# A change to a kernel

A Trainium2 kernel in Tile for eight cores. Each change is traced through the code before it is run; then its result is given, and at the end why.

## The inputs

From the reference program:

~~~python
D_MODEL = 1024
BATCH = 1
SEQ = 256
DEPTH = 1
HEAD_DIM = 64
N_Q_HEADS = D_MODEL // HEAD_DIM
N_KV_HEADS = N_Q_HEADS // 4
Q_PER_KV = N_Q_HEADS // N_KV_HEADS
ATTN_WIDTH = N_Q_HEADS * HEAD_DIM
KV_WIDTH = N_KV_HEADS * HEAD_DIM
WINDOW = 128
ATTN_BLOCK = 128
ROPE_THETA = 10000.0
CONV_WIDTH = D_MODEL
CONV_KERNEL = 3
N_BRANCH = 2
IN_WIDTH = ATTN_WIDTH + 2 * KV_WIDTH + 3 * CONV_WIDTH + N_BRANCH * D_MODEL
N_EXPERTS = 32
TOP_K = 4
D_FF = D_MODEL
SWIGLU_LIMIT = 7.0
SWIGLU_ALPHA = 1.702
MOE_BLOCK = 128
RMS_EPS = 1e-5
kernel_name = "hybrid_swa_shortconv_moe_block"
_drawn_inputs = setup_float32
def setup_float32(seed: int = 0) -> dict:
    key = jax.random.key(0)
    ks = jax.random.split(key, 20)
    f32 = jnp.float32
    nrm = lambda k, shape, s: jax.random.normal(k, shape, f32) * s
    L = DEPTH
    return {
        "x": nrm(ks[0], (BATCH, SEQ, D_MODEL), 1.0),
        "g_mix": 1.0 + nrm(ks[1], (L, D_MODEL), 0.02),
        "w_in": nrm(ks[2], (L, D_MODEL, IN_WIDTH), D_MODEL ** -0.5),
        "b_in": nrm(ks[3], (L, IN_WIDTH), 0.02),
        "sinks": nrm(ks[4], (L, N_Q_HEADS), 0.5),
        "w_conv": nrm(ks[5], (L, CONV_KERNEL, CONV_WIDTH), CONV_KERNEL ** -0.5),
        "w_attn_o": nrm(ks[6], (L, ATTN_WIDTH, D_MODEL), ATTN_WIDTH ** -0.5),
        "w_conv_o": nrm(ks[7], (L, CONV_WIDTH, D_MODEL), CONV_WIDTH ** -0.5),
        "w_out": nrm(ks[8], (L, D_MODEL, D_MODEL), D_MODEL ** -0.5),
        "g_ffn": 1.0 + nrm(ks[9], (L, D_MODEL), 0.02),
        "w_router": nrm(ks[10], (L, D_MODEL, N_EXPERTS), D_MODEL ** -0.5),
        "b_router": nrm(ks[11], (L, N_EXPERTS), 0.01),
        "w_gate": nrm(ks[12], (L, N_EXPERTS, D_MODEL, D_FF), D_MODEL ** -0.5),
        "b_gate": nrm(ks[13], (L, N_EXPERTS, D_FF), 0.02),
        "w_up": nrm(ks[14], (L, N_EXPERTS, D_MODEL, D_FF), D_MODEL ** -0.5),
        "b_up": nrm(ks[15], (L, N_EXPERTS, D_FF), 0.02),
        "w_down": nrm(ks[16], (L, N_EXPERTS, D_FF, D_MODEL), D_FF ** -0.5),
        "b_down": nrm(ks[17], (L, N_EXPERTS, D_MODEL), 0.02),
        "g_final": 1.0 + nrm(ks[18], (D_MODEL,), 0.02),
    }
def setup_float32(seed=0):
    import zlib
    import numpy as np
    out = dict(_drawn_inputs(seed))
    spreads = {}
    factors = {'sinks': 4.911, 'b_gate': 6.776, 'b_up': 8.0, 'b_down': 6.53, 'g_final': 2.902}
    for name, (base, spread) in spreads.items():
        noise = np.random.default_rng([zlib.crc32(name.encode()), seed]).standard_normal(out[name].shape)
        drawn = base * np.exp(spread * noise) if base else spread * noise
        out[name] = __import__('jax').numpy.asarray(drawn.astype(out[name].dtype))
    for name, factor in factors.items():
        out[name] = (out[name] * factor).astype(out[name].dtype)
    return out
def setup_inputs():
    return {k: jnp.asarray(v).astype(jnp.bfloat16) for k, v in setup_float32(0).items()}
~~~

## The kernel

This version passes the check below. Parts that the changes do not touch are left out, as marked.

~~~python
import math
import ml_dtypes
import numpy as np
from concourse import bass, mybir
from concourse.replica_groups import get_hbm_peer
ALL = ("core_a", "core_b", "hbm")
SWAP = ("hbm", "core_a", "core_b")
GROUPS = [list(range(8))]
BF = mybir.dt.bfloat16
F32 = mybir.dt.float32
OP = mybir.AluOpType
ACT = mybir.ActivationFunctionType
AX = mybir.AxisListType
CAP = 64
MORE = 256 - CAP
NWARM = 13
NCH = 4
CW = 1024 // NCH
def input_shard_spec():
    return {
        "sinks": (None, ALL),
        "w_conv": (None, None, ALL),
# ... lines 23 to 26 left out
        "w_gate": (None, ALL, None, None),
        "b_gate": (None, ALL, None),
        "w_up": (None, ALL, None, None),
        "b_up": (None, ALL, None),
        "w_down": (None, ALL, None, None),
        "b_down": (None, ALL, None),
    }
def rope_tables():
    inv = 10000.0 ** (-np.arange(32, dtype=np.float32) / 32)
    ang = np.arange(256, dtype=np.float32)[None, :] * inv[:, None].astype(np.float32)
    return np.concatenate([np.cos(ang), np.sin(ang)], axis=1).astype(ml_dtypes.bfloat16)
def kernel(tc, ins, outs):
# ... lines 39 to 49 left out
    ):
        n_ps = [0]
        def psum(shape, dt=F32):
            n_ps[0] += 1
            return pp.tile(shape, dt, name=f"ps{n_ps[0]}", tag="ps")
        half_s = (pid_s % 2) * 4
        pair_s = pid_s // 2
        def slot(name, shape, dt, tag):
            return wp.tile(shape, dt, name=name, tag=tag)
# ... lines 59 to 64 left out
        x = ap.tile([128, 2, 512], BF, name="x", tag="x4")
# ... lines 66 to 68 left out
        mrk = cp.tile([1, 2], F32, name="mrk")
        def wseg(off, dst, n=256):
            nc.sync.dma_start(out=dst, in_=w_in[:, bass.ds(half_s, 4), bass.ds(off, n)])
            return dst
# ... lines 73 to 79 left out
        tab32 = cp.tile([32, 512], BF, name="tab32")
# ... lines 81 to 83 left out
        wcb = wseg(pair_s * 256 + 1536, s1[:, 1])
        wga = wseg(pair_s * 256 + 4608, s2[:, 0])
        wgc = wseg(pair_s * 256 + 5632, s2[:, 1])
        wou = wp.tile([128, 8, 128], BF, name="wou")
        nc.sync.dma_start(out=wou[:], in_=ins["w_out"][0].rearrange("(p o) f -> p o f", p=128))
        snk = cp.tile([1, 2], BF, name="snk")
        nc.sync.dma_start(out=snk[:], in_=ins["sinks"][0].unsqueeze(0))
        wc3 = cp.tile([3, 128], BF, name="wc3")
        nc.sync.dma_start(out=wc3[:], in_=ins["w_conv"][0])
        one = cp.tile([128, 128], F32, name="one")
        nc.vector.memset(one[:], 1.0)
        mhalf = cp.tile([128, 2], F32, name="mhalf")
        nc.vector.memset(mhalf[:], -0.5)
        onesb = cp.tile([128, 256], BF, name="onesb")
        nc.vector.memset(onesb[:], 1.0)
        zero = cp.tile([128, 128], F32, name="zero")
        nc.vector.memset(zero[:], 0.0)
        warm = cp.tile([128, 512], BF, name="warm")
        nc.vector.memset(warm[:], 0.0)
        atl = cp.tile([128, 2], F32, name="atl")
        nc.scalar.activation(atl[:], mhalf[:], ACT.Exp)
        ident = cp.tile([128, 128], BF, name="ident")
        nc.gpsimd.affine_select(ident[:], one[:], pattern=[[-1, 128]], compare_op=OP.is_equal, fill=0.0, base=0, channel_multiplier=1)
        mask = cp.tile([128, 2, 128], BF, name="mask")
        nc.gpsimd.affine_select(mask[:, 0, :], zero[:], pattern=[[1, 128]], compare_op=OP.is_ge, fill=-1e9, base=-1, channel_multiplier=-1)
        nc.gpsimd.affine_select(mask[:, 1, :], zero[:], pattern=[[-1, 128]], compare_op=OP.is_ge, fill=-1e9, base=0, channel_multiplier=1)
        ltri = cp.tile([128, 128], BF, name="ltri")
        nc.gpsimd.affine_select(ltri[:], one[:], pattern=[[1, 128]], compare_op=OP.is_ge, fill=0.0, base=-1, channel_multiplier=-1)
        iot = cp.tile([128, CAP], F32, name="iot")
        nc.gpsimd.iota(iot[:], pattern=[[1, CAP]], base=0, channel_multiplier=0, allow_small_or_imprecise_dtypes=True)
        i32c = cp.tile([128, 32], F32, name="i32c")
        last_iota = nc.gpsimd.iota(i32c[:], pattern=[[1, 32]], base=0, channel_multiplier=0, allow_small_or_imprecise_dtypes=True)
        for st in ("e0", "e1", "e2", "c", "o"):
            tc.hold_ready_signals(GROUPS, last_iota.ins, stream=st)
        def keep_warm(n, after=()):
            pw_ = psum([128, 512])
            for _ in range(n):
                w_ = nc.tensor.matmul(pw_[:], warm[:, 0:128], warm[:], start=True, stop=True)
                for i in after:
                    tc.add_manual_dep(w_.ins, i.ins.name, sync, reason="keep warm")
        keep_warm(NWARM)
        snd = slot("snd", [128, 7, 256], BF, "w_up33")
        rcv = slot("rcv", [128, 7, 256], BF, "w_up32")
        def send(name, dst, src):
            with tc.collective(replica_groups=GROUPS, shared_outs=[dst], sems=1, stream=name) as cc:
                for arm in tc.SwitchCoreId([mybir.EngineType.Pool], n=128):
                    p = get_hbm_peer(arm.pa)
                    cc.remote_dma(dst, src, remote_sem=cc.sems[0], pid=p.peer_pid, routing_id=p.peer_routing_id, dma_engine_mask=p.peer_dma_mask)
                cc.wait_inc(cc.sems[0], bin(p.peer_dma_mask).count("1"), acquire=[dst])
        ss1 = ap.tile([128, 2], F32, name="ss1")
        junk = slot("junk", [128, 512], BF, "w_gate22")
        junkv = slot("junkv", [128, 512], BF, "w_gate23")
        nc.vector.scalar_tensor_tensor(junk[:], x[:, 0, :], 1.0, x[:, 0, :], OP.mult, OP.mult, accum_out=ss1[:, 0:1])
        nc.vector.scalar_tensor_tensor(junkv[:], x[:, 1, :], 1.0, x[:, 1, :], OP.mult, OP.mult, accum_out=ss1[:, 1:2])
        pid_g = nc.gpsimd.partition_id()
        brow = cp.tile([6, 128], BF, name="brow")
        bkv = cp.tile([1, 2, 64], BF, name="bkv")
        with tc.issue_after(last_iota.ins):
            nc.gpsimd.dma_start(out=brow[0:1, :], in_=b_in[:, bass.ds(pid_g * 128, 128)])
            nc.gpsimd.dma_start(
                out=brow[1:6, :],
                in_=b_in[:, 1536:].rearrange("a (s f) -> (a s) f", f=1024)[:, bass.ds(pid_g * 128, 128)],
            )
            nc.gpsimd.dma_start(
                out=bkv[:], in_=b_in[:, 1024:1536].rearrange("a (j f) -> a j f", j=2)[:, :, bass.ds((pid_g // 2) * 64, 64)]
            )
        ssp = ap.tile([128, 2], F32, name="ssp")
        send("e0", ssp[:], ss1[:])
        ms1 = ap.tile([128, 2], F32, name="ms1")
        rs1 = ap.tile([128, 2], F32, name="rs1")
        nc.vector.tensor_tensor(ms1[:], ssp[:], ss1[:], OP.add)
        nc.vector.tensor_scalar(ms1[:], ms1[:], 1.0 / 1024.0, 1e-5, OP.mult, OP.add)
        pw1 = nc.gpsimd.tensor_tensor(rs1[:], ms1[:], mhalf[:], OP.pow)
        half_v = (pid_v % 2) * 4
        psgt = psum([128, 8])
        for o in range(8):
            nc.tensor.matmul(psgt[:, o : o + 1], gr[0:1, o * 128 : (o + 1) * 128], onesb[0:1, 0:1], start=True, stop=True)
        gTf = cp.tile([128, 4], F32, name="gTf")
        nc.vector.tensor_copy(gTf[:], psgt[:, bass.ds(half_v, 4)])
        hT = slot("hT", [128, 4, 256], BF, "w_up31")
        xT = psum([128, 2, 4, 128], BF)
        for t in range(2):
            for o in range(4):
                nc.tensor.transpose(xT[:, t, o, :], x[:, t, o * 128 : (o + 1) * 128], ident[:])
        nc.vector.tensor_tensor(hT[:, :, 0:128], xT[:, 0], gTf[:].unsqueeze(2).to_broadcast([128, 4, 128]), OP.mult)
        for o in range(4):
            nc.scalar.activation(hT[:, o, 128:256], xT[:, 1, o], ACT.Copy, scale=gTf[:, o : o + 1])
        stream = []
        small = []
        nosync = mybir.DependencyInfo(mybir.DependencyClass.NoSync, mybir.DependencyReason.DATA)
        def bulk(t, src, after=(), split_last=False):
            n = src.shape[1] // 2
            parts = [slice(0, n), slice(n, 2 * n)]
            if split_last:
                cuts = [0, 2, 4, 5, 6, 8]
                parts = [slice(a, b) for a, b in zip(cuts, cuts[1:])]
            for part in parts:
                d = nc.sync.dma_start(out=t[:, part], in_=src[:, part])
                if part.start % n:
                    continue
                for w in after:
                    tc.add_manual_dep(d.ins, w.ins.name, nosync, reason="slot order")
                if len(stream) >= 4:
                    tc.add_manual_dep(d.ins, stream[-4].ins.name, sync, reason="pace")
                stream.append(d)
                if len(stream) % 2 and len(stream) > 4 and small:
                    dst, src2 = small.pop(0)
                    nc.sync.dma_start(out=dst, in_=src2)
        wg, wu, wd = {}, {}, {}
        def load_gate_up(e, nm, dst, after=()):
            src = ins[nm][0, e].rearrange("(p o) f -> p o f", p=128)
            for h in range(4):
                t = slot(f"{nm}{e}{h}", [128, 2, 1024], BF, f"{nm}{e}{h}")
                bulk(t, src[:, 2 * h : 2 * h + 2, :], after)
                dst[e, h] = t
        def load_down(c):
            for e in range(4):
                t = slot(f"w_down{e}{c}", [128, 8, CW], BF, f"{('w_gate', 'w_up')[c % 2]}{c // 2}{e}")
                src = ins["w_down"][0, e].rearrange("(f p) d -> p f d", p=128)[:, :, c * CW : (c + 1) * CW]
                bulk(t, src, split_last=(c == NCH - 1 and e == 3))
                wd[e, c] = t
        gfw = cp.tile([1, 1024], BF, name="gfw")
        gfo = cp.tile([1, 128], BF, name="gfo")
        wr = cp.tile([128, 32], BF, name="wr")
        brt = cp.tile([16, 32], BF, name="brt")
        bgr = cp.tile([32, 2, 128], BF, name="bgr")
        bdn = cp.tile([4, 1024], BF, name="bdn")
        gfr = cp.tile([1, 1024], BF, name="gfr")
        small += [
            (gfw[:], ins["g_ffn"][:]),
            (gfo[:], ins["g_ffn"][:, bass.ds((pid_s % 2) * 512 + pair_s * 128, 128)]),
            (wr[:], ins["w_router"][0]),
            (brt[:], ins["b_router"][0].partition_broadcast(16)),
            (bgr[:, 0, :], ins["b_gate"][0].rearrange("e (f m) -> (e f) m", m=128)),
            (bgr[:, 1, :], ins["b_up"][0].rearrange("e (f m) -> (e f) m", m=128)),
            (bdn[:], ins["b_down"][0]),
            (gfr[:], ins["g_final"][:].unsqueeze(0)),
        ]
        for e in range(2):
            load_gate_up(e, "w_gate", wg)
            load_gate_up(e, "w_up", wu)
        def exchange(name, every, mine, **pat):
            with tc.collective(replica_groups=GROUPS, shared_outs=[every], sems=1, stream=name) as cc:
                (recv,) = cc.sems
                inc = cc.remote_dma_broadcast_einops(every, mine, remote_sem=recv, **pat)
                cc.wait_inc(recv, inc, acquire=[every])
        pid_t = nc.tensor.partition_id()
        own_t = (pid_t % 2) * 128
        peer_t = 128 - own_t
        nc.vector.tensor_copy(s3[:, :, 0:64], wk0)
        selkk = cp.tile([64, 128], BF, name="selkk")
        for j in range(2):
            nc.vector.tensor_copy(selkk[:, 64 * j : 64 * j + 64], ident[0:64, 0:64])
        def peer_part(w, dyn=True):
            ps = psum([128, 256])
            for o in range(4):
                nc.tensor.matmul(ps[:], w[:, o, bass.ds(peer_t, 128)] if dyn else w[:, o, :], hT[:, o, :], start=(o == 0), stop=(o == 3))
            return ps
        hS = slot("hS", [128, 4, 256], BF, "w_gate20")
        def send_part(k, ps):
            if k in (2, 4):
                nc.vector.tensor_copy(snd[:, k, :], ps[:])
            else:
                nc.scalar.activation(snd[:, k, :], ps[:], ACT.Copy)
        send_part(0, peer_part(wq))
        send_part(1, peer_part(s3[:, :, 64:192], dyn=False))
        send("e1", rcv[:, 0:2], snd[:, 0:2])
        for k, w in enumerate((wcc, wcx, wcb)):
            send_part(2 + k, peer_part(w))
        dg = slot("dg", [128, 2, 128], F32, "w_gate22")
        psr = psum([128, 2, 128])
        for t in range(2):
            nc.vector.tensor_scalar(dg[:, t, :], ident[:], rs1[:, t : t + 1], None, OP.mult)
            nc.tensor.matmul(psr[:, t, :], one[:], dg[:, t, :], start=True, stop=True)
        rsb = slot("rsb", [128, 256], F32, "w_up23")
        nc.scalar.activation(rsb[:], psr[:].rearrange("p t k -> p (t k)"), ACT.Copy)
        for k, w in enumerate((wga, wgc)):
            send_part(5 + k, peer_part(w))
        sel4 = cp.tile([32, 4, 32], BF, name="sel4")
        nc.vector.tensor_copy(sel4[:], ident[0:32, 0:32].unsqueeze(1).to_broadcast([32, 4, 32]))
        pst0 = psum([128, 512])
        nc.tensor.matmul(pst0[:], sel4[:].rearrange("p a b -> p (a b)"), tab32[:], start=True, stop=True)
        tab = cp.tile([128, 512], BF, name="tab")
        nc.scalar.activation(tab[:], pst0[:], ACT.Copy)
        cos, sin = tab[:, 0:256], tab[:, 256:512]
        send("e2", rcv[:, 2:7], snd[:, 2:7])
        for o in range(4):
            nc.vector.scalar_tensor_tensor(
                hS[:, o, :].rearrange("p (t k) -> p t k", t=2), xT[:, :, o], gTf[:, o : o + 1], rsb[:].rearrange("p (t k) -> p t k", t=2), OP.mult, OP.mult
            )
        nc.vector.tensor_tensor(rcv[:, 0:2], rcv[:, 0:2], rsb[:].unsqueeze(1).to_broadcast([128, 2, 256]), OP.mult)
        for k in range(2, 7):
            nc.gpsimd.tensor_tensor(rcv[:, k, :], rcv[:, k, :], rsb[:], OP.mult)
        mark = nc.gpsimd.memset(mrk[:], 0.0)
        tc.keep_in_program_order(mark)
        for st in ("mg", "lg", "x2", "pk", "rn"):
            tc.hold_ready_signals(GROUPS, mark.ins, stream=st)
        psb0 = psum([128, 8], BF)
        nc.tensor.transpose(psb0[:, 0:6], brow[:], ident[0:6, 0:6])
        psb1 = psum([128, 1])
        for j in range(2):
            nc.tensor.matmul(psb1[64 * j : 64 * j + 64, :], bkv[0:1, 0, :], onesb[0:1, 0:1], start=True, stop=True)
        bc = cp.tile([128, 7], F32, name="bc")
        nc.vector.tensor_copy(bc[:, 0:1], psb0[:, 0:1])
        nc.vector.tensor_copy(bc[:, 2:7], psb0[:, 1:6])
        nc.vector.tensor_copy(bc[:, 1:2], psb1[:])
        bch = cp.tile([128, 2], F32, name="bch")
        nc.vector.tensor_scalar(bch[:], bc[:, 5:7], 0.5, None, OP.mult)
        def proj(w, k):
            ps = psum([128, 256])
            for o in range(4):
                nc.tensor.matmul(ps[:], w[:, o, bass.ds(own_t, 128)], hS[:, o, :], start=(o == 0), stop=False)
            nc.tensor.matmul(ps[:], ident[:], rcv[:, k, :], start=False, stop=True)
            return ps
        def proj_k():
            ps = psum([128, 256])
            for o in range(4):
                nc.tensor.matmul(ps[:], s3[:, o, 0:128], hS[:, o, :], start=(o == 0), stop=False)
            nc.tensor.matmul(ps[:], selkk[:], rcv[0:64, 1, :], start=False, stop=True)
            return ps
        rot = cp.tile([128, 2, 2, 32], BF, name="rot")
        idv = ident[:].rearrange("p (h j d) -> p h j d", h=2, j=2)
        nc.vector.tensor_scalar(rot[:, :, 0, :], idv[:, :, 1, :], -1.0, None, OP.mult)
        nc.vector.tensor_copy(rot[:, :, 1, :], idv[:, :, 0, :])
        rot = rot[:].rearrange("p h j d -> p (h j d)")
        qk = []
        qkp = slot("qkp", [128, 4, 256], BF, "w_gate21")
        rpp = slot("rpp", [128, 4, 256], F32, "w_gate22")
        for j in range(2):
            ps = proj_k() if j else proj(wq, 0)
            raw, r = qkp[:, 2 * j], qkp[:, 2 * j + 1]
            a, b = rpp[:, 2 * j], rpp[:, 2 * j + 1]
            nc.scalar.activation(raw, ps[:], ACT.Identity, bias=bc[:, j : j + 1])
            pr = psum([128, 256])
            nc.tensor.matmul(pr[:], rot, raw, start=True, stop=True)
            nc.vector.scalar_tensor_tensor(a, ps[:], bc[:, j : j + 1], cos, OP.add, OP.mult)
            nc.vector.tensor_tensor(b, pr[:], sin, OP.mult)
            nc.vector.tensor_tensor(r, a, b, OP.add)
            qk.append(r)
        qT, kT = qk
        v = ap.tile([128, 2, 64], BF, name="v")
        psv = psum([128, 2, 64])
        for t in range(2):
            tt = slice(t * 128, (t + 1) * 128)
            for o in range(4):
                nc.tensor.matmul(psv[:, t, :], hS[:, o, tt], s3[:, o, 128:192], start=(o == 0), stop=False)
            nc.tensor.matmul(psv[:, t, :], rcv[64:128, 1, tt], ident[64:128, 64:128], start=False, stop=False)
            nc.tensor.matmul(psv[:, t, :], onesb[0:1, 0:128], bkv[0:1, 1, :], start=False, stop=True)
        nc.scalar.activation(v[:], psv[:], ACT.Copy)
        pw = psum([128, 4], BF)
        nc.tensor.transpose(pw[:, 0:3], wc3[:], ident[0:3, 0:3])
        wcv = cp.tile([128, 3], F32, name="wcv")
        nc.vector.tensor_copy(wcv[:], pw[:, 0:3])
        sk = cp.tile([128, 2], F32, name="sk")
        psk = psum([128, 2])
        nc.tensor.matmul(psk[:], onesb[0:1, 0:128], snk[:], start=True, stop=True)
        nc.vector.tensor_copy(sk[:], psk[:])
        cvp = slot("cvp", [128, 4, 256], F32, "w_up21")
        cc_sb = cvp[:, 0]
        psc = proj(wcc, 2)
        nc.scalar.activation(cc_sb, psc[:], ACT.Identity, bias=bc[:, 3:4])
        sc = []
        mx = ap.tile([128, 2, 2], F32, name="mx")
        for h in range(2):
            s = psum([128, 3, 128])
            pb = slice(64 * h, 64 * h + 64)
            nc.tensor.matmul(s[:, 0, :], ident[:], mask[:, 1, :], start=True, stop=False)
            nc.tensor.matmul(s[:, 0, :], qT[pb, 0:128], kT[pb, 0:128], start=False, stop=True)
            nc.tensor.matmul(s[:, 1:3, :], ident[:], mask[:], start=True, stop=False)
            nc.tensor.matmul(s[:, 1:3, :], qT[pb, 128:256], kT[pb, :], start=False, stop=True)
            nc.vector.tensor_reduce(mx[:, h, 0:1], s[:, 0, :], axis=AX.X, op=OP.max)
            nc.vector.tensor_reduce(mx[:, h, 1:2], s[:, 1:3, :], axis=AX.XY, op=OP.max)
            sc.append(s)
        m = ap.tile([128, 2, 2], F32, name="m")
        skb = sk[:].unsqueeze(2).to_broadcast([128, 2, 2])
        nc.vector.scalar_tensor_tensor(m[:], mx[:], 0.125, skb, OP.mult, OP.max)
        nm_ = ap.tile([128, 2, 2], F32, name="nm")
        nc.vector.tensor_scalar(nm_[:], m[:], -1.0, None, OP.mult)
        esd = ap.tile([128, 2, 2], F32, name="esd")
        nc.vector.tensor_tensor(esd[:], skb, m[:], OP.subtract)
        den = ap.tile([128, 2, 2], F32, name="den")
        pr_ = slot("probs", [128, 2, 3, 128], BF, "w_gate23")
        for h in range(2):
            nc.scalar.activation(pr_[:, h, 0, :], sc[h][:, 0, :], ACT.Exp, bias=nm_[:, h, 0:1], scale=0.125, accum_out=den[:, h, 0:1])
            nc.scalar.activation(pr_[:, h, 1:3, :], sc[h][:, 1:3, :], ACT.Exp, bias=nm_[:, h, 1:2], scale=0.125, accum_out=den[:, h, 1:2])
        es = ap.tile([128, 2, 2], F32, name="es")
        nc.scalar.activation(es[:], esd[:], ACT.Exp)
        dn2 = ap.tile([128, 2, 2], F32, name="dn2")
        nc.vector.tensor_tensor(dn2[:], den[:], es[:], OP.add)
        rd = ap.tile([128, 2, 2], F32, name="rd")
        nc.vector.reciprocal(rd[:], dn2[:])
        psx = proj(wcx, 3)
        u = slot("u", [128, 258], F32, "w_up22")
        nc.gpsimd.memset(u[:, 0:2], 0.0)
        nc.vector.scalar_tensor_tensor(u[:, 2:258], psx[:], bc[:, 4:5], cc_sb, OP.add, OP.mult)
        y1 = cvp[:, 1]
        nc.vector.tensor_scalar(y1, u[:, 0:256], wcv[:, 0:1], None, OP.mult)
        y2 = cvp[:, 2]
        nc.vector.scalar_tensor_tensor(y2, u[:, 1:257], wcv[:, 1:2], y1, OP.mult, OP.add)
        y3 = cvp[:, 3]
        nc.vector.scalar_tensor_tensor(y3, u[:, 2:258], wcv[:, 2:3], y2, OP.mult, OP.add)
        psb = proj(wcb, 4)
        oc = ap.tile([128, 2, 256], BF, name="oc")
        oc_w = [nc.vector.scalar_tensor_tensor(oc[:, 1, :], psb[:], bc[:, 2:3], y3, OP.add, OP.mult)]
        co_all = ap.tile([128, 2, 8, 256], BF, name="co_all", tag="big8")
        c_all, o_all = co_all[:, 0], co_all[:, 1]
        exchange("c", c_all, oc[:, 1, :], repeat="R (a o) t -> S (R a) o t", sizes={"o": 8})
        pT = slot("pT", [128, 2, 3, 128], BF, "w_up20")
        po = psum([128, 256])
        for h in range(2):
            nc.vector.tensor_scalar(pr_[:, h, 0, :], pr_[:, h, 0, :], rd[:, h, 0:1], None, OP.mult)
            nc.vector.tensor_scalar(pr_[:, h, 1:3, :], pr_[:, h, 1:3, :], rd[:, h, 1:2], None, OP.mult)
            pt = psum([128, 3, 128], BF)
            for j in range(3):
                nc.tensor.transpose(pt[:, j, :], pr_[:, h, j, :], ident[:])
            if h == 0:
                nc.vector.tensor_copy(pT[:, h], pt[:])
            else:
                nc.scalar.activation(pT[:, h], pt[:], ACT.Copy)
            ob = slice(64 * h, 64 * h + 64)
            nc.tensor.matmul(po[ob, 0:128], v[:, 0, :], pT[:, h, 0, :], start=True, stop=True)
            nc.tensor.matmul(po[ob, 128:256], v[:, 0, :], pT[:, h, 1, :], start=True, stop=False)
            nc.tensor.matmul(po[ob, 128:256], v[:, 1, :], pT[:, h, 2, :], start=False, stop=True)
        oc_w.append(nc.scalar.activation(oc[:, 0, :], po[:], ACT.Copy))
        exchange("o", o_all, oc[:, 0, :], repeat="R (a o) t -> S (R a) o t", sizes={"o": 8})
        tg = []
        for k, w in ((0, wga), (1, wgc)):
            ps = proj(w, 5 + k)
            t = ap.tile([128, 256], F32, name=f"tg{k}")
            oc_w.append(nc.scalar.activation(t[:], ps[:], ACT.Tanh, scale=0.5, bias=bch[:, k : k + 1]))
            tg.append(t)
        atl3 = cp.tile([128, 1], F32, name="atl3")
        nc.scalar.activation(atl3[:], tg[1][:, 0:1], ACT.Copy)
        nc.scalar.activation(atl3[:], one[:, 0:1], ACT.Sqrt)
        load_gate_up(2, "w_gate", wg, oc_w)
        load_gate_up(2, "w_up", wu)
        load_gate_up(3, "w_gate", wg)
        sel16f = cp.tile([128, 16], F32, name="sel16f")
        nc.vector.tensor_reduce(sel16f[:], ident[:].rearrange("k (r a) -> k a r", a=16), axis=AX.X, op=OP.add)
        sel32 = cp.tile([128, 32], BF, name="sel32")
        nc.vector.memset(sel32[:], 0.0)
        nc.vector.tensor_copy(sel32[:, 0:16], sel16f[:])
        selx = cp.tile([128, 16], BF, name="selx")
        nc.vector.tensor_copy(selx[:], ident[:, bass.ds(pid_v * 16, 16)])
        iown = cp.tile([128, 4], F32, name="iown")
        nc.vector.tensor_copy(iown[:], i32c[:, bass.ds(pid_v * 4, 4)])
        xs = ap.tile([128, 2, 128], BF, name="xs")
        nc.vector.tensor_copy(xs[:], x[:, :, bass.ds((pid_v // 2) * 128, 128)])
        psx0 = psum([128, 2, 128], BF)
        for t in range(2):
            nc.tensor.transpose(psx0[:, t, :], xs[:, t, :], ident[:])
        xsT = ap.tile([128, 256], BF, name="xsT")
        nc.vector.tensor_copy(xsT[:], psx0[:].rearrange("p t k -> p (t k)"))
        gfTf = cp.tile([128, 8], F32, name="gfTf")
        psgf = psum([128, 9])
        for o in range(8):
            nc.tensor.matmul(psgf[:, o : o + 1], gfw[0:1, o::8], onesb[0:1, 0:1], start=True, stop=True)
        nc.tensor.matmul(psgf[:, 8:9], gfo[:], onesb[0:1, 0:1], start=True, stop=True)
        nc.vector.tensor_copy(gfTf[:], psgf[:, 0:8])
        gfof = cp.tile([128, 1], F32, name="gfof")
        nc.vector.tensor_copy(gfof[:], psgf[:, 8:9])
        wrg = cp.tile([128, 32], F32, name="wrg")
        nc.vector.tensor_scalar(wrg[:], wr[:], gfof[:, 0:1], None, OP.mult)
        gfin = cp.tile([128, 1024], BF, name="gfin")
        for k in range(2):
            psg0 = psum([128, 512])
            nc.tensor.matmul(psg0[:], onesb[0:1, 0:128], gfr[:, k * 512 : (k + 1) * 512], start=True, stop=True)
            nc.vector.tensor_copy(gfin[:, k * 512 : (k + 1) * 512], psg0[:])
        psbg = psum([128, 2, 32], BF)
        for k in range(2):
            nc.tensor.transpose(psbg[:, k, :], bgr[:, k, :], ident[0:32, 0:32])
        bgu = cp.tile([128, 2, 32], F32, name="bgu")
        nc.vector.tensor_copy(bgu, psbg[:])
        mm = []
        for k, w, src in ((1, wco, c_all), (0, wao, o_all)):
            ps = psum([128, 256])
            for r in range(8):
                py_w = [nc.tensor.matmul(ps[:], w[:, r, :], src[:, r, :], start=(r == 0), stop=(r == 7))]
            ma = ap.tile([128, 256], F32, name=f"ma{k}")
            nc.vector.scalar_tensor_tensor(ma[:], tg[k][:], 1.0, ps[:], OP.add, OP.mult)
            mm.append(ma)
        mg = ap.tile([128, 256], BF, name="mg")
        nc.vector.tensor_tensor(mg[:], mm[0][:], mm[1][:], OP.add)
        mg_all = ap.tile([128, 8, 256], BF, name="mg_all", tag="big4")
        exchange("mg", mg_all[:], mg[:], repeat="R (a o) t -> S (R a) o t", sizes={"o": 8})
        psd = psum([128, 256])
        for r in range(8):
            nc.tensor.matmul(psd[:], wou[:, r, :], mg_all[:, r, :], start=(r == 0), stop=(r == 7))
        x2T = ap.tile([128, 256], F32, name="x2T")
        nc.vector.scalar_tensor_tensor(x2T[:], psd[:], 0.5, xsT[:], OP.mult, OP.add)
        sq = ap.tile([128, 256], F32, name="sq")
        nc.scalar.activation(sq[:], x2T[:], ACT.Square)
        psl = psum([128, 2, 33])
        for t in range(2):
            ts = slice(t * 128, (t + 1) * 128)
            nc.tensor.matmul(psl[:, t, 0:32], x2T[:, ts], wrg[:], start=True, stop=True)
            nc.tensor.matmul(psl[:, t, 32:33], sq[:, ts], one[:, 0:1], start=True, stop=True)
        lgp = ap.tile([128, 2, 33], F32, name="lgp")
        nc.vector.tensor_copy(lgp[:], psl[:])
        lgg = ap.tile([128, 2, 33], F32, name="lgg")
        exchange("lg", lgg[:], lgp[:], rearrange="R (S a) t f -> S (R a) t f")
        x2b = ap.tile([128, 256], BF, name="x2b")
        nc.vector.tensor_copy(x2b[:], x2T[:])
        ps2 = psum([128, 2, 128], BF)
        for t in range(2):
            nc.tensor.transpose(ps2[:, t, :], x2b[:, t * 128 : (t + 1) * 128], ident[:])
        x2n = ap.tile([128, 2, 128], BF, name="x2n")
        nc.scalar.activation(x2n[:], ps2[:], ACT.Copy)
        x2r = slot("x2r", [128, 2, 8, 128], BF, "w_up33")
        exchange("x2", x2r[:], x2n[:], repeat="R p t f -> S p t R f")
        lgr = psum([16, 2, 33])
        nc.tensor.matmul(lgr[:], sel16f[:], lgg[:], start=True, stop=True)
        ms2 = ap.tile([16, 2], F32, name="ms2")
        raw_i = nc.vector.tensor_scalar(ms2[:], lgr[:, :, 32], 1.0 / 1024.0, 1e-5, OP.mult, OP.add)
        keep_warm(8, after=[raw_i])
        pk = ap.tile([16, 2, 9], F32, name="pk")
        sd2 = ap.tile([16, 2], F32, name="sd2")
        nc.scalar.activation(sd2[:], ms2[:], ACT.Sqrt)
        nc.vector.reciprocal(pk[:, :, 8], sd2[:])
        nc.scalar.activation(atl3[0:16, :], sd2[:, 0:1], ACT.Exp)
        lg = ap.tile([16, 2, 32], F32, name="lg")
        mx8 = ap.tile([16, 2, 8], F32, name="mx8")
        ix8 = ap.tile([16, 2, 8], mybir.dt.uint32, name="ix8")
        for t in range(2):
            nc.vector.scalar_tensor_tensor(lg[:, t, :], lgr[:, t, 0:32], pk[:, t, 8:9], brt[:], OP.mult, OP.add)
            nc.vector.max(mx8[:, t, :], lg[:, t, :])
            nc.vector.max_index(ix8[:, t, :], mx8[:, t, :], lg[:, t, :])
        nc.vector.tensor_copy(pk[:, :, 0:4], mx8[:, :, 0:4])
        nc.vector.tensor_copy(pk[:, :, 4:8], ix8[:, :, 0:4])
        pka = ap.tile([128, 2, 9], F32, name="pka")
        exchange("pk", pka[:], pk[:], repeat="R a t f -> S (R a) t f")
        x2a = ap.tile([128, 2, 1024], BF, name="x2a")
        for h in range(2):
            x2_w = nc.vector.tensor_copy(
                x2a[:].rearrange("p t (h b f) -> p t h b f", h=2, b=4)[:, :, h], x2r[:].rearrange("p t (b h) f -> p t h b f", h=2)[:, :, h]
            )
        ix8f = pka[:, :, 4:8]
        hit = ap.tile([128, 2, 4, 4], F32, name="hit")
        hit_i = nc.vector.tensor_tensor(
            hit[:], iown[:].unsqueeze(1).unsqueeze(3).to_broadcast([128, 2, 4, 4]), ix8f.unsqueeze(2).to_broadcast([128, 2, 4, 4]), OP.is_equal
        )
        tc.add_manual_dep(hit_i.ins, x2_w.ins.name, nosync, reason="order")
        selo = ap.tile([128, 2, 4], F32, name="selo")
        nc.vector.tensor_reduce(selo[:], hit[:], axis=AX.X, op=OP.add)
        selb = ap.tile([128, 2, 4], BF, name="selb")
        nc.vector.tensor_copy(selb[:], selo[:])
        psn = psum([1, 4])
        for t in range(2):
            nc.tensor.matmul(psn[:], onesb[:, 0:1], selb[:, t, :], start=(t == 0), stop=(t == 1))
        nmax = ap.tile([1, 1], F32, name="nmax")
        nc.vector.tensor_reduce(nmax[:], psn[:], axis=AX.X, op=OP.max)
        nint = ap.tile([1, 1], mybir.dt.int32, name="nint")
        nc.vector.tensor_copy(nint[:], nmax[:])
        count = nc.values_load(nint[0:1, 0:1], min_val=0, max_val=256)
        ed = ap.tile([128, 2, 4], F32, name="ed")
        raw_i = nc.vector.tensor_tensor(ed[:], pka[:, :, 0:4], pka[:, :, 0:1].to_broadcast([128, 2, 4]), OP.subtract)
        ew = ap.tile([128, 2, 4], F32, name="ew")
        nc.scalar.activation(ew[:], ed[:], ACT.Exp)
        pps = psum([128, 2, 4])
        nc.tensor.matmul(pps[:, 0, :], ltri[:], selb[:, 0, :], start=True, stop=True)
        nc.tensor.matmul(pps[:, 1, :], onesb[:, 0:128], selb[:, 0, :], start=True, stop=False)
        nc.tensor.matmul(pps[:, 1, :], ltri[:], selb[:, 1, :], start=False, stop=True)
        keep_warm(4)
        off = ap.tile([128, 2, 4], F32, name="off")
        nc.vector.tensor_scalar(off[:], selo[:], -1024.0, 1024.0, OP.mult, OP.add)
        pos = ap.tile([128, 2, 4], F32, name="pos")
        nc.vector.tensor_tensor(pos[:], pps[:], off[:], OP.add)
        oh = ap.tile([128, 2, 4, CAP], BF, name="oh")
        pg = ap.tile([128, 2, 4, CAP], BF, name="pg")
        for t in range(2):
            nc.vector.tensor_tensor(
                oh[:, t], iot[:].unsqueeze(1).to_broadcast([128, 4, CAP]), pos[:, t, :].unsqueeze(2).to_broadcast([128, 4, CAP]), OP.is_equal
            )
            nc.vector.tensor_scalar(pg[:, t], oh[:, t], pka[:, t, 8:9], None, OP.mult)
        hg = ap.tile([128, 8, 4 * CAP], BF, name="hg", tag="big4")
        for o2 in range(4):
            ps = psum([128, 2, 4 * CAP])
            for k in range(2):
                for t in range(2):
                    nc.tensor.matmul(ps[:, k, :], x2a[:, t, 2 * o2 + k :: 8], pg[:, t].rearrange("p e s -> p (e s)"), start=(t == 0), stop=(t == 1))
            if o2 % 2:
                for k in range(2):
                    nc.scalar.activation(hg[:, 2 * o2 + k, :], ps[:, k, :], ACT.Copy, scale=gfTf[:, 2 * o2 + k : 2 * o2 + k + 1])
            else:
                nc.vector.tensor_tensor(
                    hg[:, 2 * o2 : 2 * o2 + 2, :], ps[:], gfTf[:, 2 * o2 : 2 * o2 + 2].unsqueeze(2).to_broadcast([128, 2, 4 * CAP]), OP.mult
                )
        sw = ap.tile([128, 2], F32, name="sw")
        nc.vector.tensor_reduce(sw[:], ew[:], axis=AX.X, op=OP.add)
        rsw = ap.tile([128, 2], F32, name="rsw")
        nc.vector.reciprocal(rsw[:], sw[:])
        tw = ap.tile([128, 2, 4], F32, name="tw")
        nc.vector.tensor_tensor(tw[:], ew[:], rsw[:].unsqueeze(2).to_broadcast([128, 2, 4]), OP.mult)
        hw = ap.tile([128, 2, 4, 4], F32, name="hw")
        nc.vector.tensor_tensor(hw[:], hit[:], tw[:].unsqueeze(2).to_broadcast([128, 2, 4, 4]), OP.mult)
        ownw = ap.tile([128, 2, 4], F32, name="ownw")
        nc.vector.tensor_reduce(ownw[:], hw[:], axis=AX.X, op=OP.add)
        ownb = ap.tile([128, 2, 4], BF, name="ownb")
        nc.vector.tensor_copy(ownb[:], ownw[:])
        ownh = ap.tile([128, 2, 4], F32, name="ownh")
        nc.vector.tensor_scalar(ownh[:], ownw[:], 0.5, None, OP.mult)
        pwt = ap.tile([128, 2, 4, CAP], BF, name="pwt")
        for t in range(2):
            nc.vector.tensor_tensor(pwt[:, t], oh[:, t], ownh[:, t, :].unsqueeze(2).to_broadcast([128, 4, CAP]), OP.mult)
        pc = ap.tile([128, 2, 256], BF, name="pc")
        pst = psum([128, 2, 2, 128], BF)
        for g in range(2):
            for t in range(2):
                nc.tensor.transpose(pst[:, g, t, :], pwt[:, t, 2 * g : 2 * g + 2, :].rearrange("p e s -> p (e s)"), ident[:])
        nc.scalar.activation(pc[:].rearrange("p g t -> p (g t)"), pst[:].rearrange("p g t k -> p (g t k)"), ACT.Copy)
        psw = psum([4, 2, 128], BF)
        for t in range(2):
            nc.tensor.transpose(psw[:, t, :], ownb[:, t, :], ident[:])
        wT = ap.tile([4, 256], BF, name="wT")
        nc.scalar.activation(wT[:], psw[:].rearrange("p t k -> p (t k)"), ACT.Copy)
        load_gate_up(3, "w_up", wu, py_w)
        yx = ap.tile([128, 2, 1024], BF, name="yx")
        with tc.issue_after(mark.ins):
            nc.gpsimd.memset(yx[:], 0.0)
        wdx = ap.tile([128, 8, CW], BF, name="wdx", tag="x4")
        fbt = ap.tile([128, 4096], BF, name="fbt", tag="big8")
# ... lines 605 to 607 left out
        hgx = ap.tile([128, 8, MORE], BF, name="hgx")
        tmx = ap.tile([128, 4, MORE], F32, name="tmx")
        pcx = ap.tile([128, 2, 256], BF, name="pcx")
        ybx = ap.tile([128, 2, CW], BF, name="ybx")
        posx = ap.tile([128, 2], F32, name="posx")
        with tc.If(count > CAP, label="more"):
            with tc.For_i(0, 4, 1, hint_engines=()) as e:
# ... lines 615 to 630 left out
                for t in range(2):
                    nc.vector.tensor_scalar(pgx[:, t, :], ohx[:, t, :], posx[:, t : t + 1], None, OP.mult)
                    ps = psum([128, 2, 128], BF)
                    nc.tensor.transpose(ps[:, 0, :], pgx[:, t, 0:128], ident[:])
                    nc.tensor.transpose(ps[0 : MORE - 128, 1, :], pgx[:, t, 128:MORE], ident[:])
                    nc.vector.tensor_copy(pcx[:, 0, t * 128 : (t + 1) * 128], ps[:, 0, :])
                    nc.vector.tensor_copy(pcx[0 : MORE - 128, 1, t * 128 : (t + 1) * 128], ps[0 : MORE - 128, 1, :])
                with tc.For_i(0, 8, 1, hint_engines=()) as f:
                    pgu = []
                    for k, nm in enumerate(("w_gate", "w_up")):
# ... lines 641 to 647 left out
                        pgu.append(ps)
                    nc.vector.tensor_copy(posx[:], bgu[:, :, bass.ds(e * 8 + f, 1)].rearrange("p t o -> p (t o)"))
                    nc.vector.tensor_scalar(tmx[:, 0, :], pgu[0][:], posx[:, 0:1], 7.0, OP.add, OP.min)
                    nc.scalar.activation(tmx[:, 1, :], tmx[:, 0, :], ACT.Tanh, scale=0.5 * 1.702)
# ... lines 652 to 672 left out
        ewp = ap.tile([128, 4, 8, CAP], F32, name="ewp", tag="big8")
        for e in range(4):
            psg = []
            for dst in (wg, wu):
# ... lines 677 to 686 left out
                psg.append(ps)
            bb = [bgu[:, k, e * 8 : (e + 1) * 8].unsqueeze(2).to_broadcast([128, 8, CAP]) for k in range(2)]
            g1 = ewp[:, 0]
            nc.vector.tensor_tensor(g1, psg[0][:], bb[0], OP.add)
# ... lines 691 to 698 left out
            a = ap.tile([128, 8, CAP], BF, name=f"aT{e}")
# ... lines 700 to 704 left out
        atl2 = cp.tile([128, 1], F32, name="atl2")
        nc.scalar.activation(atl2[:], aT[3][:, 0, 0:1], ACT.Copy)
        nc.scalar.activation(atl2[:], one[:, 0:1], ACT.Sqrt)
        ssf = ap.tile([64, 3], F32, name="ssf")
        ss3 = ap.tile([64, 1], F32, name="ss3")
        msl = ap.tile([64, 1], F32, name="msl")
        rsl = ap.tile([64, 1], F32, name="rsl")
        rs3 = ap.tile([128, 2], F32, name="rs3")
        HEAD = (NCH - 1) * CW
# ... lines 714 to 718 left out
        atr = ap.tile([128, 3, 128], BF, name="atr")
        adT = ap.tile([128, 3, 256], BF, name="adT")
        dsel = cp.tile([128, 128], BF, name="dsel")
# ... lines 722 to 724 left out
        def open_acc(c):
            cs = slice(c * CW, (c + 1) * CW)
            acc[c] = [psum([128, CW]) for _ in range(2)]
            for t in range(2):
                nc.tensor.matmul(acc[c][t][:], wT[:, t * 128 : (t + 1) * 128], bdn[:, cs], start=True, stop=False)
                nc.tensor.matmul(acc[c][t][:], ident[:], yx[:, t, cs], start=False, stop=False)
                nc.tensor.matmul(acc[c][t][:], dsel[:], x2a[:, t, cs], start=False, stop=False)
        def down(ps, c, g, fk, end=7):
            for f, k in fk:
                nc.tensor.matmul(ps[64 * k : 64 * k + 64, :], aT[2 * g + k][:, f, :], wd[2 * g + k, c][:, f, :], start=(f == 0), stop=(f == (end if k else 7)))
        def evac(ps):
            yb = tp.tile([128, CW], BF, name="yb", bufs=3)
            nc.scalar.activation(yb[:], ps[:], ACT.Copy)
            return yb
        def combine(c, g, yb):
            for t in range(2):
                nc.tensor.matmul(acc[c][t][:], pc[:, g, t * 128 : (t + 1) * 128], yb[:], start=False, stop=(g == 1))
        def close_acc(c, dst):
            nc.vector.tensor_copy(dst[:, 0, :], acc[c][0][:])
            nc.scalar.activation(dst[:, 1, :], acc[c][1][:], ACT.Copy)
        both = [(f, k) for f in range(8) for k in range(2)]
        with tc.manual_schedule(engines={mybir.EngineType.PE}):
            open_acc(0)
            for c in range(NCH):
# ... lines 749 to 753 left out
                if not last:
# ... lines 755 to 758 left out
                    if c == 0:
                        pat = psum([128, 3, 128], BF)
                        for i in range(3):
                            nc.tensor.transpose(pat[64:128, i, :], aT[3][:, 5 + i, :], ident[:])
                        nc.vector.tensor_copy(atr[64:128], pat[64:128])
                    if c == 1:
# ... lines 765 to 771 left out
            tc.add_manual_dep(late.ins, stream[-3].ins.name, sync, reason="behind the weights")
# ... lines 773 to 786 left out
            def own(src):
                ps = psum([64, src.shape[-1]])
                for t in range(2):
                    nc.tensor.matmul(ps[32 * t : 32 * t + 32, :], sel32[:], src[:, t, :], start=True, stop=True)
                return ps
# ... lines 792 to 797 left out
        def spread(name, dst, src):
            with tc.collective(replica_groups=GROUPS, shared_outs=[dst], sems=1, stream=name) as cc:
                (recv,) = cc.sems
                inc = 0
                for t in range(2):
                    inc += cc.remote_dma_broadcast_einops(dst[:, t, :], src[32 * t : 32 * t + 16, :], remote_sem=recv, repeat="R a f -> S (R a) f")
                cc.wait_inc(recv, inc, acquire=[dst])
        junk2 = tp.tile([64, 512], BF, name="junk2", bufs=1)
        with tc.manual_schedule(engines={mybir.EngineType.DVE}):
# ... lines 807 to 818 left out
            def scale(eng, t, cs):
                xo = xg[:, t, cs]
                if eng is nc.scalar:
                    nc.scalar.activation(xo, xo, ACT.Copy, scale=rs3[:, t : t + 1])
                else:
                    nc.vector.tensor_scalar(xo, xo, rs3[:, t : t + 1], None, OP.mult)
            A, B = slice(0, 640), slice(640, 1024)
# ... lines 826 to 833 left out
~~~

## The check

Each version is built for the chip and then run in the instruction-level simulator with its race detector on. The run must end, and the outputs must be finite and agree with the reference within bounds. A version can fail by a data race, a semaphore race, a deadlock, NaN or inf, wrong values, a read of memory that it has not written, or a refusal by the build. The simulator fills memory that was never written with NaN and refuses most reads of bytes that still belong to an earlier tile. Tile gives a tile its slot at its first write; tiles of one tag take their slots in the order in which the code first writes them, while other ready work may be reordered; a deadlock over slots is found when the kernel is built.

## Change 1, to the kernel above

~~~diff
--- before.py
+++ after.py
@@ -206,7 +206,7 @@
         gfo = cp.tile([1, 128], BF, name="gfo")
         wr = cp.tile([128, 32], BF, name="wr")
         brt = cp.tile([16, 32], BF, name="brt")
-        bgr = cp.tile([32, 2, 128], BF, name="bgr")
+        bgr = slot("bgr", [8, 1024], BF, "w_up33")
         bdn = cp.tile([4, 1024], BF, name="bdn")
         gfr = cp.tile([1, 1024], BF, name="gfr")
         small += [
@@ -214,8 +214,8 @@
             (gfo[:], ins["g_ffn"][:, bass.ds((pid_s % 2) * 512 + pair_s * 128, 128)]),
             (wr[:], ins["w_router"][0]),
             (brt[:], ins["b_router"][0].partition_broadcast(16)),
-            (bgr[:, 0, :], ins["b_gate"][0].rearrange("e (f m) -> (e f) m", m=128)),
-            (bgr[:, 1, :], ins["b_up"][0].rearrange("e (f m) -> (e f) m", m=128)),
+            (bgr[0:4, :], ins["b_gate"][0]),
+            (bgr[4:8, :], ins["b_up"][0]),
             (bdn[:], ins["b_down"][0]),
             (gfr[:], ins["g_final"][:].unsqueeze(0)),
         ]
@@ -449,11 +449,11 @@
             psg0 = psum([128, 512])
             nc.tensor.matmul(psg0[:], onesb[0:1, 0:128], gfr[:, k * 512 : (k + 1) * 512], start=True, stop=True)
             nc.vector.tensor_copy(gfin[:, k * 512 : (k + 1) * 512], psg0[:])
-        psbg = psum([128, 2, 32], BF)
-        for k in range(2):
-            nc.tensor.transpose(psbg[:, k, :], bgr[:, k, :], ident[0:32, 0:32])
+        psbg = psum([128, 8, 8], BF)
+        for f in range(8):
+            nc.tensor.transpose(psbg[:, f, :], bgr[:, f * 128 : (f + 1) * 128], ident[0:8, 0:8])
         bgu = cp.tile([128, 2, 32], F32, name="bgu")
-        nc.vector.tensor_copy(bgu, psbg[:])
+        nc.vector.tensor_copy(bgu[:].rearrange("p k (e f) -> p k e f", f=8), psbg[:].rearrange("p f (k e) -> p k e f", k=2))
         mm = []
         for k, w, src in ((1, wco, c_all), (0, wao, o_all)):
             ps = psum([128, 256])
~~~

### Trace

1. The diff, hunk by hunk.
   - Hunk 1: `bgr` changes from a tile of pool `cp`, [32, 2, 128], to `slot("bgr", [8, 1024], BF, "w_up33")` in pool `wp`. It needs 2048 bytes per partition.
   - Hunk 2: the two bias entries of `small` now write `bgr[0:4, :]` from `b_gate` and `bgr[4:8, :]` from `b_up`. Their places in the list, fifth and sixth, are unchanged.
   - Hunk 3: `psbg` changes from [128, 2, 32] to [128, 8, 8] BF, still with tag "ps". Eight transposes replace two, and the copy to `bgu` permutes (f, k, e) into (k, e, f).

2. Do the new bias layout and its indices agree with the old ones? The shard of `b_gate` has 32/8 = 4 experts, so `ins["b_gate"][0]` is [4, 1024] and fills rows 0 to 3; `b_up` fills rows 4 to 7. Row j is k*4 + e. Transpose f takes columns f*128 to f*128+127, so `psbg[m, f, k*4+e]` is bias k, expert e, element f*128+m. The copy puts that at `bgu[m, k, e*8+f]`. The old row `(e f)` was also e*8+f. First (k=0, e=0, f=0) goes to column 0, middle (0, 2, 3) to 19, last (1, 3, 7) to 31. The layout agrees.

3. Are the operands legal? Each transpose has an [8, 128] input, an [8, 8] identity at partition 0 and a [128, 8] bf16 output. The Trainium skill's PSUM page warns that a 2-byte transpose writes pairs as whole words. Here each run is 8 elements and starts at f*16 bytes, so every pair is an aligned word. The tile takes 128 bytes of one bank, and nothing accumulates there. The copy reads PSUM as its only tensor input and writes F32 to SBUF. The DMA to partition 4 takes its partitions from dim 0. These operands close cleanly.

4. Which tiles use tag "w_up33"? The printed lines give `snd = slot("snd", [128, 7, 256], BF, "w_up33")`, the new `bgr`, `x2r = slot("x2r", ..., "w_up33")`, and the h = 3 tile of `load_gate_up(3, "w_up", wu, py_w)`. `load_down` uses row numbers c // 2, that is 0 or 1, so it never takes this tag. The largest tile is 2*1024*2 = 4096 bytes, so `bgr` adds no space to the tag and frees 512 bytes in `cp`.

5. How many slots has the tag? The line that opens `wp` is left out. The printed tags alone are 2 names * 4 experts * 4 quarters = 32, each 4 KiB, or 128 KiB per partition with one slot each. Two slots would need 256 KiB, above the 224 KiB of a partition on the Trainium skill's SBUF page. So the tag has one slot, and its tiles take turns.

6. In what order are these tiles first written? The `slot` call for `snd` stands first, but a slot is taken at the first write. The writes of `bgr` come from `small.pop(0)` inside `bulk`. For a gate or up quarter `src.shape[1]` is 2, so n = 1 and the parts start at 0 and 1. `part.start % n` is 0 for both, and each quarter appends two stream entries.
   - A pop needs an odd `len(stream)` above 4. Length 5 pops `gfw`, 7 `gfo`, 9 `wr`, 11 `brt`, 13 `bgr[0:4]`, 15 `bgr[4:8]`, 17 `bdn`, 19 `gfr`.
   - `w_gate` of expert 0 ends at length 8 and `w_up` of expert 0 covers 9 to 16. So `bgr` is written in the second `load_gate_up` call, at h = 2 (13) and h = 3 (15).
   - The loop ends at length 32. Only after it come `def send_part` and `send_part(0, peer_part(wq))`, whose `nc.scalar.activation(snd[:, k, :], ...)` is the first write of `snd`.
   The order of the tag is therefore `bgr`, `snd`, `x2r`, `w_up33`.

7. When does `bgr` give its slot up? Its last readers are the eight `nc.tensor.transpose(psbg[:, f, :], ...)`, which stand after `load_gate_up(3, "w_gate", wg)` and after the `gfin` loop. `snd` cannot be placed until these have run. Can they run early? Their data needs only the bias DMAs and `ident`, and ready work may be reordered, so data alone forbids nothing. Their output `psbg`, however, is a tile of tag "ps" and must take its turn among the "ps" tiles in code order.

8. Can the "ps" tag reach `psbg` while `snd` has no slot? PSUM has 8 banks per partition, and a PSUM tile is padded to a bank, so at most 8 "ps" tiles are live whatever the left-out `bufs` is.
   - `peer_part` makes seven tiles: wq, s3, wcc, wcx, wcb, wga, wgc. Each is released only after its `send_part` writes `snd[:, k, :]` for k = 0 to 6. With `snd` unplaced, all seven stay held.
   - One bank at most is left for the tiles between them and `psbg`. `psr`, `pst0`, `psb0` and `psb1` can come and go through it, if `xT` is out of the way.
   - Next is `proj(wq, 0)`. Its last matmul reads `rcv[:, 0, :]`. `rcv[:, 0:2]` is filled by `send("e1", rcv[:, 0:2], snd[:, 0:2])`, whose source is `snd`. That tile cannot be finished or read out, so the eighth bank is held too.
   - `proj_k`, `pr`, `psv`, the scores and many more "ps" tiles still stand before `psbg`.
   With fewer banks the tag stops earlier.

9. The cycle, written out: the first write of `snd` waits for the release of `bgr`; that release waits for the transposes; the transposes wait for the bank of `psbg`; that bank waits for earlier "ps" tiles; those wait for `send_part` to write `snd`, and for the exchange that sends it. Could another line break it? `snd` has no other tag, no copy of `bgr` is made elsewhere, and no printed line empties a `peer_part` tile except `send_part`. The cycle holds on every schedule, because the orders within both tags are fixed by the code.

10. Remaining places. `x2r` and the last weight tile come after `snd` in the tag, as before, and only inherit the stop. The bulk DMA `after` lists are unchanged. The bias DMAs carry no semaphore written by hand. No race or wrong value is met first, since the slots are assigned when the kernel is built.

11. Weighing: the index mapping, the transposes and the space are sound. The fault is the early first write of `bgr` in a one-slot tag that `snd` needs before `bgr` can be read. It is certain rather than possible, and the forecast is a deadlock over slots found at build time.

Verdict before the run: it deadlocks (chance of passing: 3 in 100).

### Result

The version deadlocked.

~~~text
concourse.bass_interp.DeadlockException: Deadlock detected!
Tile snd_192 (needed by I-445, InstActivation from kernel.py::247) is waiting for a slot of tag 'w_up33' of pool 'wts' (bufs=1); all of that tag's slots are held by bgr_374.
Tile w_down33_1996 (needed by I-1998, InstDMACopy from kernel.py::181) is waiting for a slot of tag 'w_up13' of pool 'wts' (bufs=1); all of that tag's slots are held by w_up13_430.
If the tiles on a line above must be live at the same time, raise bufs= for their tag or give some of them another tag.
Core 0, ins I-454, BassTileSwitchBlock from kernel.py::129 deadlocked waiting for instruction I-451, InstActivation from kernel.py::247 to complete in instruction I-454
Core 0, ins I-454, BassTileSwitchBlock from kernel.py::129 deadlocked waiting for instruction I-445, InstActivation from kernel.py::247 to complete in instruction I-454
Core 0, ins I-583, InstRemoteWaitInc from kernel.py::132 deadlocked waiting for instruction I-532, InstRemoteDMAHostgenTriggerAnt from kernel.py::131 to start in instruction I-583
Core 0, ins I-583, InstRemoteWaitInc from kernel.py::132 deadlocked waiting for instruction I-507, InstRemoteDMAHostgenTriggerAnt from kernel.py::131 to start in instruction I-583
Co
~~~

## Trying a fix

Step 9 found it: snd_192 waits for 'w_up33' (bufs=1), held by bgr_374; the cut message's other lines follow. The repair needs a tag whose earlier tile dies before `proj` and whose next comes after `psbg`: 'w_up31', between `hT` and the last `w_up` load.

~~~diff
--- before.py
+++ after.py
@@ -207,5 +207,5 @@
         wr = cp.tile([128, 32], BF, name="wr")
         brt = cp.tile([16, 32], BF, name="brt")
-        bgr = slot("bgr", [8, 1024], BF, "w_up33")
+        bgr = slot("bgr", [8, 1024], BF, "w_up31")
         bdn = cp.tile([4, 1024], BF, name="bdn")
         gfr = cp.tile([1, 1024], BF, name="gfr")
~~~

`hT` is written before `bgr` and last read by `peer_part(wgc)`, which needs no later weight load, so `bgr` gets the slot. The next printed tile of the tag, quarter 1 of expert 3's `w_up`, is written after the transposes. `snd` is first in its own tag again. The 2048 bytes fit the 4096-byte slot. The risk is the bias DMAs now waiting on the sync queue among the weights; nothing printed before `hT` dies needs those. Chance of passing: 88 in 100.

The patched version passed the check.

The run confirms that a slot in 'w_up31' ends the cycle and that the bias layout passes; it says nothing of a chip, where it was not run. The patch cures the fault and keeps the whole change. It gives up an overlap: the bias loads now wait for `hT`'s last read. "The repair needs a tag" is too strong: any placement with enough space would do in which nothing that must run before the transposes waits for `bgr`'s release and nothing that `bgr` waits for needs the bias. Freeing `snd` alone is not enough: in 'w_up32' `bgr` would stand before `rcv`, which `proj` reads.

## Why change 1 failed

Tile gives a slot at the first write, and the tiles of a one-slot tag follow one another in code order. A tile may therefore stand in front of another only if its last read can run without that other tile. `bgr` broke this through `psbg`. Before the change `bgr` had its own place in `cp`, so `snd` was first of the printed tiles of its tag and waited for no bias.

On a chip. The build stops while the instructions are being ordered, so no program exists and nothing reaches a chip.

The trace in hindsight. The forecast was right. Step 6 decided it, by running the `small` list and finding `bgr` written at lengths 13 and 15, before `snd`; steps 7 to 9 closed the cycle.

Step 5 inferred one slot because the line opening `wp` is left out; the message's bufs=1 settles it. Step 8 reasoned under an upper limit of 8 "ps" slots, since that pool's `bufs` is not printed; the result does not confirm the exact tile at which "ps" stops. The pass of the patched version supports the layout, operand and index checks of steps 2 and 3, whose lines it keeps. The trace named no second fault, and none showed once the first was gone.

To carry over. When a tile moves onto a shared one-slot tag, find its first write in code order, then check that its last read can run before the tag's next tile is written, and that the last read of the tag's previous tile can run before the moved tile is written. Follow the reader's output tile too, since its own tag (here "ps") can depend on that next tile.
